# A change to a kernel

A Trainium2 kernel in raw Bass. Each change is traced through the code before it is run; then its result is given, and at the end why.

## The inputs

From the reference program:

~~~python
D_MODEL = 1024
BATCH = 1
SEQ = 512
DEPTH = 2
GRID_W = 64
CTX_LEN = 256
CONV_W = 512
CONV_K = 31
CONV_GROUPS = 8
RWKV_W = D_MODEL - CONV_W
HEAD = 64
N_HEADS = RWKV_W // HEAD
DECAY_RANK = 64
ICLR_RANK = 64
GATE_RANK = 160
SHIFT_K = 3
CONV_IN = 2 * CONV_W
RWKV_IN = 3 * RWKV_W + DECAY_RANK + ICLR_RANK + GATE_RANK
IN_COLS = CONV_IN + RWKV_IN
D_FF = -(-8 * D_MODEL // (3 * 256)) * 256
RMS_EPS = 1e-6
LN_EPS = 1e-5
GN_EPS = 64e-5
DECAY_SCALE = 0.606531
DEPTH_2 = 1
HEAD_DIM = 64
GQA_HEADS = 8
GQA_KV_HEADS = 2
GQA_GROUP = GQA_HEADS // GQA_KV_HEADS
DIFF_HEADS = 4
DIFF_V_DIM = 2 * HEAD_DIM
MIX_WIDTH = GQA_HEADS * HEAD_DIM + DIFF_HEADS * DIFF_V_DIM
A_Q_COLS = GQA_HEADS * HEAD_DIM
A_KV_COLS = GQA_KV_HEADS * HEAD_DIM
B_QK_COLS = DIFF_HEADS * 2 * HEAD_DIM
B_V_COLS = DIFF_HEADS * DIFF_V_DIM
QKV_COLS = A_Q_COLS + 2 * A_KV_COLS + 2 * B_QK_COLS + B_V_COLS
Q_BLOCK = 128
ROPE_THETA = 10000.0
N_EXPERTS = 32
TOP_K = 4
D_FF_2 = D_MODEL
SWIGLU_LIMIT = 7.0
def setup_inputs(seed=0):
    out = dict(first_inputs(seed))
    for name, value in second_inputs(seed + 1).items():
        if name != "x":
            out[name + "_2"] = value
    return out
def setup_inputs(seed=0):
    import zlib
    import numpy as np
    out = dict(_drawn_inputs(seed))
    spreads = {}
    factors = {'norm1_g': 3.325,
     'norm2_g': 4.054,
     'conv_b': 4.714,
     'cnorm_g': 6.199,
     'cnorm_b': 6.209,
     'decay_up': 3.767,
     'gn_g': 7.01,
     'gn_b': 6.611,
     'g_attn_2': 4.298,
     'gqa_q_norm_2': 8.0,
     'gqa_k_norm_2': 8.0,
     'diff_lambda_2': 2.799,
     'diff_subln_2': 3.944,
     'b_router_2': 17.981,
     'b_in_2': 8.0,
     'b_out_2': 25.687,
     'g_ffn_2': 2.785}
    for name, (base, spread) in spreads.items():
        noise = np.random.default_rng([zlib.crc32(name.encode()), seed]).standard_normal(out[name].shape)
        drawn = base * np.exp(spread * noise) if base else spread * noise
        out[name] = __import__('jax').numpy.asarray(drawn.astype(out[name].dtype))
    for name, factor in factors.items():
        out[name] = (out[name] * factor).astype(out[name].dtype)
    return out
~~~

## The kernel

This version passes the check below. Parts that the changes do not touch are left out, as marked.

~~~python
import numpy as np
from contextlib import ExitStack, contextmanager
import concourse.bass as bass
from concourse import mybir
F32 = mybir.dt.float32
U32, I32, F32R = mybir.dt.uint32, mybir.dt.int32, mybir.dt.float32r
ALU = mybir.AluOpType
ACT = mybir.ActivationFunctionType
AX_X = mybir.AxisListType.X
P = 128
DM = 1024
KT = DM // P
SEQ, CTX = 512, 256
GRID_W, GRID_R = 64, 8
GAP = 15
XO = CTX + GAP
W = XO + SEQ
# ... lines 18 to 27 left out
TK, TQ = KEYS // P, SEQ // P
NE, TOPK, CAP = 32, 4, P
# ... lines 30 to 86 left out
class Counts:
# ... lines 88 to 91 left out
    def next(self, sem, more=1):
        self.seen[sem] = self.seen.get(sem, 0) + more
        return self.value(sem, self.seen[sem])
    def skip(self, sem, more=1):
        self.seen[sem] = self.seen.get(sem, 0) + more
# ... lines 97 to 112 left out
        for sem in set(self.seen) | set(per):
# ... lines 114 to 116 left out
class Results:
# ... lines 118 to 124 left out
    def place(self, owner):
        j = self.pair(owner)
        stands = self.last.get(j, (None, 0))
        self.last[j] = (owner, self.n[owner])
        return (j,) + stands
# ... lines 130 to 144 left out
def build(nc, ins, out):
    ctx = ExitStack()
    with ctx:
        def sb(name, cols, parts=P):
            return ctx.enter_context(nc.sbuf_tensor(name, [parts, cols], F32))[:, :]
# ... lines 150 to 153 left out
        def sem(name):
            return ctx.enter_context(nc.semaphore(name))
        xt = sb("xt", KT * W).rearrange("p (k w) -> p k w", k=KT)
        ht, ht_low = (t.rearrange("p (k w) -> p k w", k=KT) for t in sb_split("ht", KT * W))
# ... lines 158 to 176 left out
        act_ff = work[:, 0:FT * (SEQ + CTX)].rearrange("p (k w) -> p k w", k=FT)
# ... lines 178 to 180 left out
        rec = work[:, zoff:zoff + 21 * 512 + 64]
        def wide(i, n=1):
# ... lines 183 to 188 stand in the diff
            assert at[0] <= work.shape[1], at[0]
            return work[:, at[0] - n:at[0]]
# ... lines 191 to 215 left out
        slots_ht = [[t.rearrange("p k w -> p (k w)")[:, SLOT * i:SLOT * i + SLOT] for i in range(2)] for t in (ht, ht_low)]
# ... lines 217 to 228 left out
        expv, rank_j, place = (carve(TQ * TOPK).rearrange("p (t j) -> p t j", t=TQ) for _ in range(3))
# ... lines 230 to 241 left out
        def Cn(name, rows=P):
            o, c = COFF[name]
            return con[0:rows, o:o + c]
# ... lines 245 to 247 left out
        ident = Cn("ident")
        id64 = Cn("id64")
# ... lines 250 to 254 left out
        ready = {o: sem(f"product_ready_{o}") for o in ("dve", "act")}
        freed = {o: sem(f"product_read_{o}") for o in ("dve", "act")}
        dve_chain = sem("dve_chain")
        cond_ready = sem("cond_ready")
        cond_spread = sem("cond_spread")
        modulated = sem("modulated")
# ... lines 261 to 266 stand in the diff
        raw_used = sem("raw_used")
        shifted = sem("shifted")
# ... lines 269 to 376 left out
            turn(r, NE - 1, last=True)
        def xs(t):
# ... lines 379 to 384 stand in the diff
            return t.rearrange("p (c r) -> p r c", r=GRID_R) if layer == 1 else t.rearrange("p (r c) -> p r c", c=GRID_W)
        def natural(t):
            return t.rearrange("p (r c) -> p r c", c=GRID_W)
        def halves(j):
            return psum[:, 2 * j, :], psum[:, 2 * j + 1, 0:CTX]
# ... lines 390 to 413 left out
        spare = xt.rearrange("p k w -> p (k w)")
# ... lines 415 to 437 left out
        def _(sp):
# ... lines 439 to 442 left out
            for s in range(RING):
                sp.dma_start(ring[:, s, :], stream[s]).then_inc(slot_loaded[s], 16)
                if s == 0:
                    for k in range(KT):
                        sp.dma_start(xs(xt[:, k, :]), ins["x_cm"][:, k, :]).then_inc(x_in, 16)
                        sp.dma_start(cs(xt[:, k, :]), ins["ctx_cm"][:, k, :]).then_inc(x_in, 16)
# ... lines 449 to 497 left out
        def _(pool):
# ... lines 499 to 501 left out
            for layer in range(2):
                pool.wait_ge(x_updated, 2 * layer + 1)
# ... lines 504 to 509 left out
            pool.dma_start(cs(xt), ins["ctx2_cm"]).then_inc(ctx2_in, 16)
# ... lines 511 to 535 left out
            def scatter(n):
# ... lines 537 to 541 left out
                pool.indirect_dma_start(sum_rows, tokens_of(n), y_sel, None, compute_op=ALU.add).then_inc(scattered, 16)
# ... lines 543 to 561 left out
        def _(pe):
# ... lines 563 to 567 left out
            def matmul(*args, **kwargs):
                mm = pe.matmul(*args, **kwargs)
                if used_up[0]:
                    mm.then_inc(slot_used, used_up[0])
                    used_up[0] = 0
                return mm
# ... lines 574 to 578 left out
            def product(owner, terms, with_ctx=True, rows=P, used=0, with_x=True):
                j, stands, n_stands = banks.place(owner)
                if stands:
                    pe.wait_ge(freed[stands], n_stands)
                px, pc = halves(j)
                n = len(terms)
                for i, (lhs, rhs) in enumerate(terms):
                    if with_x:
                        mm = matmul(px[0:rows], lhs, xs(rhs), start=(i == 0), stop=(i == n - 1))
                if with_ctx:
                    for i, (lhs, rhs) in enumerate(terms):
                        mm = matmul(pc[0:rows], lhs, cs(rhs), start=(i == 0), stop=(i == n - 1))
                mm.then_inc(ready[owner], 1)
                used_up[0] += used
            def mod_slot(wide):
                wt = take_slot().rearrange("p (k c) -> p k c", k=KT)
                j, stands, n_stands = banks.place("act")
                if stands:
                    pe.wait_ge(freed[stands], n_stands)
# ... lines 598 to 603 left out
            def mod_turn(q, rows):
                pe.wait_ge(freed["act"], row_filled[0])
                j, stands, n_stands = banks.place("act")
                if stands:
                    pe.wait_ge(freed[stands], n_stands)
                for k in range(KT):
                    mm = matmul(psum[:, 2 * j, 2 * k:2 * k + 2], rows[:, q % 2, 128 * k:128 * k + 128], Cn("quarters"), start=True, stop=True)
                mm.then_inc(ready["act"], 1)
            def by_tile(owner, terms, signal, with_ctx=True, used=0):
                j, stands, n_stands = banks.place(owner)
                if stands:
                    pe.wait_ge(freed[stands], n_stands)
                for k, (lhs, rhs) in enumerate(terms):
                    pe.wait_ge(signal, w.next(signal))
                    for f, b in parts(with_ctx):
# ... lines 619 to 626 stand in the diff
                for step, n, h in input_steps(layer):
                    if step == "mod":
# ... lines 629 to 633 left out
                    if step == "key":
                        if h:
                            pe.wait_ge(kk_sq, w.next(kk_sq))
                            product("dve", [(Cn("head_sum"), rs)])
# ... lines 638 to 643 left out
                    if n == 0:
                        by_tile(owner, [(wt[:, k, a:b], ht[:, k, :]) for k in range(KT)], h_ready)
                        continue
                    product(owner, [(wt[:, k, a:b], ht[:, k, :]) for k in range(KT)], rows=b - a,
                            used=int(h == (1 if n < 16 or n >= 20 else 2 if n < 19 else 0)))
            def group_norm(base, with_ctx):
                for t in range(4):
                    product("dve", [(Cn("head_mean"), ht[:, base + t, :])], with_ctx)
                for t in range(4):
                    pe.wait_ge(sq_grp, w.next(sq_grp))
                    product("act", [(Cn("head_mean"), scr[:, t, :])], with_ctx)
            def conv_norm(layer):
                pe.wait_ge(conv_out, layer + 1)
                for t in range(4):
                    if t >= 2:
                        pe.wait_ge(conv_centred, 4 * layer + t - 1)
                    for f, b in parts(layer == 0):
                        mm = matmul(halves(t % 2)[b], Cn("head_mean"), f(ht[:, t, :]), start=True, stop=True)
                    mm.then_inc(conv_mean, 1)
                for t in range(4):
# ... lines 664 to 667 left out
                    for f, b in parts(layer == 0):
# ... lines 669 to 805 left out
            def mix_out(gup, with_ctx):
# ... lines 807 to 810 left out
                for t in range(4):
                    j, stands, n_stands = banks.place("dve")
                    if stands:
                        pe.wait_ge(freed[stands], n_stands)
# ... lines 815 to 834 left out
            def split_product(owner, h, w_low, with_ctx, first):
                j, stands, n_stands = banks.place(owner)
                if stands:
                    pe.wait_ge(freed[stands], n_stands)
                pe.wait_ge(weights_split, w.next(weights_split))
                for k in range(KT):
                    if first:
                        pe.wait_ge(input_split, w.next(input_split))
                    for f, b in parts(with_ctx):
                        dst = halves(j)[b]
# ... lines 845 to 849 left out
            def feed_forward(with_ctx):
                w.skip(h_ready, KT)
# ... lines 852 to 858 left out
                for t in range(4):
                    parts = [take_slot().rearrange("p (k c) -> p k c", k=KT) for _ in range(3)]
                    for h in range(2):
                        j, stands, n_stands = banks.place("dve")
                        if stands:
                            pe.wait_ge(freed[stands], n_stands)
                        px, pc = halves(j)
                        dsts = ((px, CTX, 768), (pc, 0, CTX))[:2 if with_ctx else 1]
                        for dst, a, b in dsts:
                            for k in range(FT):
                                mm = matmul(dst, parts[k // 8][:, k % 8, 128 * h:128 * h + 128], act_ff[:, k, a:b],
# ... lines 870 to 876 left out
            for q in range(2):
                for _ in range(4):
# ... lines 879 to 885 stand in the diff
                pe.wait_ge(state, w.next(state))
                recurrence(lora, layer)
# ... lines 888 to 897 stand in the diff
                if slot < 8:
                    for _ in range(2):
                        mod_slot(cond_wide_2[:, 0])
            def qkv():
                pe.wait_ge(cond_spread, w.next(cond_spread))
                for n, cols in enumerate((256, 256, 128)):
                    wt = take_slot().rearrange("p (k c) -> p k c", k=KT)
                    for t in range(TK):
                        j, stands, n_stands = banks.place("act")
                        if stands:
                            pe.wait_ge(freed[stands], n_stands)
                        c = P * t if t < 2 else XO + P * (t - 2)
                        for k in range(KT):
                            if n == 0 and t == 0:
                                pe.wait_ge(h_ready, w.next(h_ready))
                            mm = matmul(psum[:, 2 * j, 0:cols], ht[:, k, c:c + P], wt[:, k, 0:cols], start=(k == 0), stop=(k == KT - 1))
# ... lines 914 to 916 left out
                for t in range(7):
                    wt = take_slot().rearrange("p (k c) -> p k c", k=KT)
                    for h in range(2):
                        product("act", [(wt[:, k, 128 * h:128 * h + 128], ht[:, k, :]) for k in range(KT)],
                                with_ctx=t in (0, 5, 6), used=h)
                    mods_after(3 + t)
                for t in range(6):
                    pe.wait_ge(head_sq, w.next(head_sq))
                    j, stands, n_stands = banks.place("act")
                    if stands:
                        pe.wait_ge(freed[stands], n_stands)
                    mm = matmul(psum[:, 2 * j, :], Cn("head_mean"), sq_buf[:, t, CTX:KEYS], start=True, stop=True)
                    if t < 2:
                        mm = matmul(psum[:, 2 * j + 1, 0:CTX], Cn("head_mean"), sq_buf[:, t, 0:CTX], start=True, stop=True)
                    mm.then_inc(ready["act"], 1)
                for t in range(14):
                    if t < 6:
                        pe.wait_ge(qk_normed, w.next(qk_normed))
                    j, stands, n_stands = banks.place("dve")
                    if stands:
                        pe.wait_ge(freed[stands], n_stands)
                    src = k_buf[:, t, CTX:KEYS] if t < 2 else q_buf[:, t - 2, :] if t < 10 else k_buf[:, t - 8, CTX:KEYS]
                    matmul(psum[:, 2 * j, :], C2("rot"), src, start=True, stop=True).then_inc(ready["dve"], 1)
            def attention():
                pe.wait_ge(roped, w.next(roped, 14))
                turned = {}
                for step, n in attention_steps():
                    head, qt, maps = GROUPS[n]
                    if step == "scores":
                        for kind, tile, key, r in maps:
                            j, stands, n_stands = banks.place("act")
                            if stands:
                                pe.wait_ge(freed[stands], n_stands)
# ... lines 950 to 953 left out
                    elif step == "turn_over":
                        pe.wait_ge(prob_ready, w.next(prob_ready))
                        j, stands, n_stands = banks.place("act")
                        if stands:
                            pe.wait_ge(freed[stands], n_stands)
# ... lines 959 to 963 left out
                    else:
                        pe.wait_ge(freed["act"], turned[n])
                        j, stands, n_stands = banks.place("act")
                        if stands:
                            pe.wait_ge(freed[stands], n_stands)
# ... lines 969 to 974 left out
                for t in range(4):
                    pe.wait_ge(head_sq, w.next(head_sq))
                    j, stands, n_stands = banks.place("act")
                    if stands:
                        pe.wait_ge(freed[stands], n_stands)
                    matmul(psum[:, 2 * j, :], Cn("mean_dm"), q_buf[:, t, :], start=True, stop=True).then_inc(ready["act"], 1)
            def routing():
                misc = take_slot()
                for t in range(TQ):
                    j, stands, n_stands = banks.place("dve")
                    if stands:
                        pe.wait_ge(freed[stands], n_stands)
# ... lines 987 to 992 left out
                for t in range(TQ):
                    j, stands, n_stands = banks.place("act")
                    if stands:
                        pe.wait_ge(freed[stands], n_stands)
# ... lines 997 to 1000 left out
                for t in range(TQ + 1):
                    j, stands, n_stands = banks.place("dve")
                    if stands:
                        pe.wait_ge(freed[stands], n_stands)
# ... lines 1005 to 1008 left out
                j, stands, n_stands = banks.place("dve")
                if stands:
                    pe.wait_ge(freed[stands], n_stands)
# ... lines 1012 to 1015 left out
                for t in range(TQ):
                    j, stands, n_stands = banks.place("act")
                    if stands:
                        pe.wait_ge(freed[stands], n_stands)
# ... lines 1020 to 1077 left out
            def experts(r):
# ... lines 1079 to 1091 left out
                per = {one_hot_ready: 1, hidden_read: 1, act_high_ready: 1, gathered: 16, y_ready: 1, x_high_ready: 1, x_low_ready: 1,
                       act_ready: 1}
                expert_turns(r, turn, lambda n: w.loop(pe, [n], per))
# ... lines 1095 to 1105 stand in the diff
            experts(0)
            pe.wait_ge(rank_ready, 1)
# ... lines 1108 to 1118 left out
            for k in range(KT):
                mm = pe.matmul(psum[:, 0, :], Cn("mean_dm"), xs(ht[:, k, :]), start=(k == 0), stop=(k == KT - 1))
            mm.then_inc(fin_ms, 1)
            pe.wait_ge(fin_x, KT)
            for t in range(TQ):
                for k in range(KT):
                    mm = pe.transpose(psum[:, 2 * t + k // 4, P * (k % 4):P * (k % 4) + P], xt[:, k, XO + P * t:XO + P * t + P], ident)
                mm.then_inc(fin_tok, 1)
        @block.vector
        def _(dve):
# ... lines 1129 to 1131 left out
            def modulation(layer, q0, q1):
# ... lines 1133 to 1136 left out
                tt(flat, flat, V(f"ada_b{layer}", KT * q0, n).rearrange("p (k c) -> p k c", c=1).to_broadcast([P, n, 2]), ALU.add
# ... lines 1138 to 1140 left out
                norm_g = V(f"norm{1 + h}{layer}", 0, 8).rearrange("p (k c) -> p k c", c=1).to_broadcast([P, KT, 2])
                stt(g[:, h], m[:, 3 * h + 1], 1.0, norm_g, ALU.add, ALU.mult).then_inc(modulated, 1)
                dve.wait_ge(modulated, w.next(modulated))
            def spread_conditions(blocks, wide):
                dve.memset(wide, 0.0).then_inc(dve_chain, 1)
                dve.wait_ge(dve_chain, w.next(dve_chain))
                for i, b in enumerate(blocks):
# ... lines 1148 to 1153 stand in the diff
                for k in range(KT):
                    if final:
                        stt(xs(xt[:, k, :]), xs(xt[:, k, :]), V(final, k), xs(rs), ALU.mult, ALU.mult).then_inc(x_tile, 1)
                        continue
                    for f, b in parts(with_ctx):
                        ins = stt(f(ht[:, k, :]), f(xt[:, k, :]), gain[layer % 2][:, which, k, b:b + 1], f(rs), ALU.mult, ALU.mult)
                    ins.then_inc(normed, 1)
                if final:
                    dve.wait_ge(x_tile, w.next(x_tile, KT))
            def clear_pads():
                dve.memset(zp, 0.0)
                dve.memset(tmp, 0.0).then_inc(zeroed, 1)
                dve.wait_ge(zeroed, w.next(zeroed))
            def gated_value(layer, c):
                j = banks.pair("dve")
                dve.wait_ge(ready["dve"], banks.n["dve"])
                px, pc = halves(j)
                dve.wait_ge(freed["act"], gate_read[c])
                z = zp[:, c, GAP:GAP + W]
                tt(grid(xs(z), layer), natural(px), grid(xs(kk[:, c, :]), layer), ALU.mult)
                tt(cs(z), pc, cs(kk[:, c, :]), ALU.mult).then_inc(freed["dve"], 1)
                if c % 2:
                    dve.wait_ge(freed["dve"], banks.n["dve"])
            def conv_taps(layer, first, last):
                for i in range(first, last):
# ... lines 1179 to 1181 left out
                    if k:
                        dve.wait_ge(conv_tap, w.seen[conv_tap] - i + before + 1)
                        ins = stt(ht[:, c, a:W] if k == TAPS - 1 else acc, src, wt, acc, ALU.mult, ALU.add)
                    else:
                        ins = ts(acc, src, wt, V(f"conv_b{layer}", c), ALU.mult, ALU.add)
                    ins.then_inc(conv_tap, 1)
                    w.skip(conv_tap)
            def token_shift(layer, n):
# ... lines 1190 to 1198 left out
                stt(dst, src[:, 0:W], tap(0), dst, ALU.mult, ALU.add).then_inc(dve_chain, 1)
                dve.wait_ge(dve_chain, w.next(dve_chain))
                stt(dst, src[:, 2:2 + W], tap(2), dst, ALU.mult, ALU.add).then_inc(raw_used, 1)
# ... lines 1202 to 1277 left out
            def recurrence(layer):
# ... lines 1279 to 1296 left out
                def halves_of_tangents(j):
                    dve.wait_ge(read_of["rate"], c0 + 2 * j + 2)
                    ts(R_th, R_th, 0.5, 0.5, ALU.mult, ALU.add).then_inc(r_half, 1)
# ... lines 1300 to 1304 left out
                def sums_of_decays(i):
                    for g in range(2):
                        dve.tensor_tensor_scan(R_li[:, g].rearrange("p k c -> p (k c)"), Cn("scan")[:, 0:256], decay(i, g).rearrange("p k c -> p (k c)"),
                                               0.0, ALU.mult, ALU.add).then_inc(dve_chain, 1)
# ... lines 1309 to 1314 left out
                    tt(R_li[:, 1], R_lx[:, 1], decay(i, 1), ALU.add).then_inc(r_cum, 1)
                def keys(i):
                    for g in range(2):
                        tt(R_bh[:, g], at(kk, i, g), rate(i, g), ALU.mult)
                    for g in range(2):
                        stt(R_kh[:, g], rate(i, g), -1.0, k_a, ALU.add, ALU.mult).then_inc(dve_chain, 1)
                    chained(2)
                    for g in range(2):
                        stt(R_kh[:, g], R_kh[:, g], 1.0, at(rkv[:, 4:8, :], i, g), ALU.add, ALU.mult).then_inc(dve_chain, 1)
# ... lines 1324 to 1379 left out
                def new_state(i):
# ... lines 1381 to 1384 left out
                    tt(R_s, R_s, ps, ALU.add).then_inc(read_of["s"], 1)
# ... lines 1386 to 1429 left out
            def mix_out(layer):
# ... lines 1431 to 1434 left out
                for t in range(4):
                    j = banks.pair("dve")
                    dve.wait_ge(ready["dve"], banks.n["dve"])
                    for f, b in parts(layer == 0):
                        ins = tt(f(scr[:, t, :]), halves(j)[b], f(v[:, t, :]), ALU.mult)
# ... lines 1440 to 1442 left out
                    for f, b in parts(layer == 0):
                        ins = tt(f(scr[:, t, :]), f(scr[:, t, :]), f(ht[:, 4 + t, :]), ALU.add)
                    ins.then_inc(dve_chain, 1)
                dve.wait_ge(dve_chain, w.next(dve_chain, 4))
                for t in range(4):
                    j = banks.pair("dve")
                    dve.wait_ge(ready["dve"], banks.n["dve"])
# ... lines 1450 to 1456 stand in the diff
                    px, pc = halves(j)
                    x = xs(xt[:, k, :])
                    if permuted and layer == 1:
                        x = x.rearrange("p (r c) -> p c r", c=GRID_W)
                        px = px.rearrange("p (c r) -> p c r", r=GRID_R)
                    ins = stt(x, px, mod[layer % 2][:, gate, k, 0:1], x, ALU.mult, ALU.add)
                    if with_ctx:
                        c = cs(xt[:, k, :])
                        ins = stt(c, pc, mod[layer % 2][:, gate, k, 1:2], c, ALU.mult, ALU.add)
# ... lines 1466 to 1471 stand in the diff
                slot0 = FF_SLOT[layer]
                n0 = dict(banks.n)
                products = [("act", "act", "dve", "dve")[i % 4] for i in range(2 * FT)]
                def split_weights(i):
# ... lines 1476 to 1484 left out
                    w.skip(weights_split)
                split_weights(0)
                split_weights(1)
                for k in range(KT):
                    dve.wait_ge(h_ready, w.next(h_ready))
                    for f, b in parts(with_ctx):
                        ins = dve.tensor_copy(f(ht_high[:, k, :]), f(ht[:, k, :]))
                    ins.then_inc(dve_chain, 1)
                    dve.wait_ge(dve_chain, w.next(dve_chain))
                    for f, b in parts(with_ctx):
                        ins = tt(f(ht_low[:, k, :]), f(ht[:, k, :]), f(ht_high[:, k, :]).bitcast(F32), ALU.subtract)
                    ins.then_inc(input_split, 1)
                for i, owner in enumerate(products):
                    j = banks.pair(owner)
                    if owner == "dve":
                        n = i // 4 * 2 + i % 2
                        dve.wait_ge(ready["dve"], banks.n["dve"])
                        px, pc = halves(j)
                        dve.wait_ge(freed["act"], banks.n["act"] - 1 + i % 2)
                        s = silu_ff[:, n % 4, :]
                        ins = tt(act_ff[:, n, CTX:768], px, s[:, CTX:768], ALU.mult)
                        if with_ctx:
                            ins = tt(act_ff[:, n, 0:CTX], pc, s[:, 0:CTX], ALU.mult)
# ... lines 1508 to 1510 left out
            def updated():
                dve.memset(mark, 0.0).then_inc(x_updated, 1)
                dve.wait_ge(x_updated, w.next(x_updated))
            dve.wait_ge(consts_in, 32)
            dve.memset(xt[:, :, CTX:XO], 0.0).then_inc(dve_chain, 1)
# ... lines 1516 to 1523 left out
            for layer in range(2):
# ... lines 1525 to 1527 left out
                else:
                    for _ in range(2 * 5):
# ... lines 1530 to 1535 stand in the diff
                input_projection(layer)
                modulation(layer, 2, 6)
                modulation(layer + 1, 0, 2)
                dve.wait_ge(spilled, 16 * (layer + 1))
                dve.memset(R_s, 0.0).then_inc(state, 1)
                dve.wait_ge(state, w.next(state))
                recurrence(layer)
# ... lines 1543 to 1553 stand in the diff
                v = C2("lam").rearrange("p (a b c) -> p a b c", a=2, b=2)
                prod = rope_tmp[:, 0:2 * 64].rearrange("p (a c) -> p a c", a=2)
                tt(prod, v[:, :, 0, :], v[:, :, 1, :], ALU.mult).then_inc(dve_chain, 1)
                dve.wait_ge(dve_chain, w.next(dve_chain))
                dve.tensor_reduce(lam[:, 0:2], prod, AX_X, ALU.add).then_inc(lam_ready, 1)
                dve.wait_ge(lam_ready, w.next(lam_ready))
                dve.wait_ge(lam_exp, w.next(lam_exp))
                stt(lam[:, 4:5], lam[:, 3:4], -LAMBDA_INIT, lam[:, 2:3], ALU.add, ALU.subtract).then_inc(dve_chain, 1)
# ... lines 1562 to 1564 left out
            def norm_and_rope():
# ... lines 1566 to 1569 left out
                for t in range(6):
                    dve.wait_ge(gstd, w.next(gstd))
                    dst, a = (k_buf[:, t, :], 0) if t < 2 else (q_buf[:, t - 2, :], CTX)
                    stt(dst, dst, V("k_norm" if t < 2 else "q_norm"), sq_buf[:, t, a:KEYS], ALU.mult, ALU.mult).then_inc(qk_normed, 1)
                dve.wait_ge(qk_normed, w.next(qk_normed, 6))
                for t in range(14):
                    j = banks.pair("dve")
                    dve.wait_ge(ready["dve"], banks.n["dve"])
                    dst = k_buf[:, t, CTX:KEYS] if t < 2 else q_buf[:, t - 2, :] if t < 10 else k_buf[:, t - 8, CTX:KEYS]
# ... lines 1579 to 1581 left out
                    tt(dst, dst, rope_tmp, ALU.add).then_inc(roped, 1)
                    dve.wait_ge(roped, w.next(roped))
            def attention():
                numbers, n_map = [], 0
                def finish(n):
# ... lines 1587 to 1599 left out
                    stt(a, prob[:, (first + 1) % 6, :], row_inv[:, first + 1:first + 2], a, ALU.mult, ALU.add).then_inc(prob_ready, 1)
# ... lines 1601 to 1631 left out
            def routing():
                for t in range(TQ):
                    j = banks.pair("dve")
                    dve.wait_ge(ready["dve"], banks.n["dve"])
                    tt(logit[:, t, :], psum[:, 2 * j, 0:NE], C2("b_router"), ALU.add).then_inc(freed["dve"], 1)
# ... lines 1637 to 1656 left out
                dve.tensor_reduce(picked, hot.rearrange("p t j e -> p t e j"), AX_X, ALU.add).then_inc(gates_ready, 1)
                dve.wait_ge(gates_ready, w.next(gates_ready))
                dve.wait_ge(top_exp, w.next(top_exp))
                dve.tensor_reduce(esum, expv, AX_X, ALU.add).then_inc(dve_chain, 1)
# ... lines 1661 to 1671 left out
                dve.tensor_reduce(gates, hot_gate.rearrange("p t j e -> p t e j"), AX_X, ALU.add).then_inc(gates_ready, 1)
# ... lines 1673 to 1679 left out
                dve.tensor_reduce(rank_j, hot_rank, AX_X, ALU.add).then_inc(dve_chain, 1)
                dve.wait_ge(dve_chain, w.next(dve_chain))
                stt(place.bitcast(U32), rank_j, float(NE), picks, ALU.mult, ALU.add).then_inc(places_ready, 1)
# ... lines 1683 to 1718 left out
            def experts(r):
                def turn(r, e, last=False):
# ... lines 1721 to 1732 left out
                    stt(lin, lin, 1.0, glu, ALU.add, ALU.mult).then_inc(dve_chain, 1)
# ... lines 1734 to 1750 left out
            dve.wait_ge(con2_in, 16)
            dve.wait_ge(ctx2_in, 16)
# ... lines 1753 to 1763 stand in the diff
            experts(0)
            over = dve.alloc_register("over_dve")
# ... lines 1766 to 1769 left out
            for k in range(KT):
                dve.wait_ge(fin_sum, k + 1)
                x = xs(xt[:, k, :])
                ins = stt(x, psum[:, k, :], mod[0][:, 5, k, 0:1], x, ALU.mult, ALU.add)
            ins.then_inc(fin_chain, 1)
            dve.wait_ge(fin_chain, 1)
            tt(xs(ht), xs(xt), xs(xt), ALU.mult).then_inc(fin_sq, 1)
            dve.wait_ge(fin_std, 1)
            for k in range(KT):
                stt(xs(xt[:, k, :]), xs(xt[:, k, :]), V("final2", k), xs(rs), ALU.mult, ALU.mult).then_inc(fin_x, 1)
# ... lines 1780 to 1783 left out
        def _(act):
# ... lines 1785 to 1790 left out
                fn(rows[:, q % 2, 256 * i:256 * i + 256], psum[:, 2 * j, 0:256], ACT.Copy).then_inc(freed["act"], 1)
            def mod_turn(block_n, q):
# ... lines 1793 to 1805 stand in the diff
                act.wait_ge(ready["act"], banks.n["act"])
                for f, b in parts(with_ctx):
                    ins = fn(f(rs), halves(j)[b], ACT.Ln, bias=EPS)
                ins.then_inc(freed["act"], 1)
                act.wait_ge(freed["act"], banks.n["act"])
                for f, b in parts(with_ctx):
                    ins = fn(f(rs), f(rs), ACT.Exp, scale=-0.5)
                ins.then_inc(std_ready, 1)
                for k in range(0 if final else KT):
                    act.wait_ge(normed, w.next(normed))
                    for f, b in parts(with_ctx):
                        ins = fn(f(ht[:, k, :]), f(ht[:, k, :]), ACT.Identity, bias=mod[layer % 2][:, shift, k, b:b + 1])
                    ins.then_inc(h_ready, 1)
            def gate_sigmoid(layer, c):
                j = banks.pair("act")
                act.wait_ge(ready["act"], banks.n["act"])
                px, pc = halves(j)
                g = kk[:, c, :]
                fn(grid(xs(g), layer), natural(px), ACT.Sigmoid)
                fn(cs(g), pc, ACT.Sigmoid).then_inc(freed["act"], 1)
            def raw_column(layer, n):
                j = banks.pair("act")
                act.wait_ge(ready["act"], banks.n["act"])
                px, pc = halves(j)
# ... lines 1830 to 1834 left out
                fn(grid(xs(dst), layer), natural(px[0:rows]), ACT.Copy)
                fn(cs(dst), pc[0:rows], ACT.Copy).then_inc(freed["act"], 1)
# ... lines 1837 to 1841 left out
            def key_norm():
                banks.pair("dve")
                act.wait_ge(freed["dve"], banks.n["dve"])
                for f, b in parts(True):
# ... lines 1846 to 1851 left out
            def input_projection(layer):
                for step, n, h in input_steps(layer):
                    if step == "key":
                        if h:
                            key_norm()
                        else:
                            act.wait_ge(kk_raw, w.next(kk_raw))
                            fn(rs, kk[:, n, :], ACT.Square).then_inc(kk_sq, 1)
# ... lines 1860 to 1969 left out
            def feed_forward(with_ctx):
                for t in range(FT // 2):
                    for h in range(2):
# ... lines 1973 to 1975 left out
                        px, pc = halves(j)
# ... lines 1977 to 1979 left out
                        ins = fn(s[:, CTX:768], px, ACT.Silu)
                        if with_ctx:
                            ins = fn(s[:, 0:CTX], pc, ACT.Silu)
# ... lines 1983 to 1987 left out
                fn(condv[b], V(f"cond{b}", 0, 16).rearrange("p (k c) -> p k c", k=KT), ACT.Silu).then_inc(cond_ready, 1)
            for q in range(2):
# ... lines 1990 to 1999 stand in the diff
                group_norm(4, layer == 0, GN_EPS)
                for t in range(4):
                    act.wait_ge(grp_normed, w.next(grp_normed))
                    for f, b in parts(layer == 0):
                        ins = fn(f(ht[:, 4 + t, :]), f(ht[:, 4 + t, :]), ACT.Identity, bias=V(f"gn_b{layer}", t), scale=V(f"gn_g{layer}", t))
# ... lines 2005 to 2016 stand in the diff
                if slot < 8:
                    for i in range(2 * slot, 2 * slot + 2):
                        mod_part(row_2, 2 + i // 4, i % 4)
            def projections():
# ... lines 2021 to 2027 left out
                for t in range(14):
                    j = banks.pair("act")
                    act.wait_ge(ready["act"], banks.n["act"])
                    px, pc = halves(j)
                    keys = t < 2 or t >= 10
                    dst = k_buf[:, t if t < 2 else t - 8, CTX:KEYS] if keys else q_buf[:, t - 2, :]
                    fn(dst, px, ACT.Copy)
                    if keys:
                        ins = fn(k_buf[:, t if t < 2 else t - 8, 0:CTX], pc, ACT.Copy)
                    if t < 6:
                        fn(sq_buf[:, t, CTX:KEYS], px, ACT.Square)
                        if t < 2:
                            fn(sq_buf[:, t, 0:CTX], pc, ACT.Square)
# ... lines 2041 to 2047 left out
                for t in range(6):
                    j = banks.pair("act")
                    act.wait_ge(ready["act"], banks.n["act"])
                    px, pc = halves(j)
                    ins = fn(sq_buf[:, t, CTX:KEYS], px, ACT.Ln, bias=EPS)
                    if t < 2:
                        ins = fn(sq_buf[:, t, 0:CTX], pc, ACT.Ln, bias=EPS)
# ... lines 2055 to 2061 left out
            def attention():
                n_map = [0]
                for step, n in attention_steps():
# ... lines 2065 to 2080 left out
                    else:
                        j = banks.pair("act")
                        act.wait_ge(ready["act"], banks.n["act"])
                        if head < 8:
                            r = slice(64 * (head % 2), 64 * (head % 2) + 64)
                            fn(xs(ht[r, head // 2, :]), psum[r, 2 * j, :], ACT.Copy).then_inc(freed["act"], 1)
                        else:
                            fn(xs(ht[:, 4 + head - 8, :]), psum[:, 2 * j, :], ACT.Copy)
                            fn(q_buf[:, head - 8, :], psum[:, 2 * j, :], ACT.Square).then_inc(head_sq, 1)
# ... lines 2090 to 2158 left out
                act_high_part()
                gated_rows()
# ... lines 2161 to 2172 stand in the diff
            over = act.alloc_register("over_act")
            act.reg_load(over, flag[0:1, 0:1].bitcast(mybir.dt.int32))
# ... lines 2175 to 2178 left out
            fn(xs(rs), psum[:, 0, :], ACT.Ln, bias=EPS).then_inc(fin_log, 1)
            act.wait_ge(fin_log, 1)
            fn(xs(rs), xs(rs), ACT.Exp, scale=-0.5).then_inc(fin_std, 1)
def constants():
# ... lines 2183 to 2189 left out
    put("mean_dm", 1.0 / DM)
# ... lines 2191 to 2328 left out
    ins = {n: nc.dram_tensor(n, a.shape, F32, kind="ExternalInput").ap() for n, a in arrays.items()}
# ... lines 2330 to 2333 left out
~~~

## The check

Each version is built for the chip and then run in the instruction-level simulator with its race detector on. The run must end, and the outputs must be finite and agree with the reference within bounds. A version can fail by a data race, a semaphore race, a deadlock, NaN or inf, wrong values, a read of memory that it has not written, or a refusal by the build. The simulator fills memory that was never written with NaN and refuses most reads of bytes that still belong to an earlier tile.

## Change 1, to the kernel above

~~~diff
--- before.py
+++ after.py
@@ -183,6 +183,8 @@
             return rec[:, 512 * i:512 * (i + n)]
         sq_mix = work[:, 0:KT * W].rearrange("p (k w) -> p k w", k=KT)
         sq_attn = work[:, KT * W:2 * KT * W].rearrange("p (k w) -> p k w", k=KT)
+        sums_of = {"ht": [ht[:, i, :] for i in range(3)], "mix": [sq_mix[:, i, :] for i in range(3)],
+                   "attn": [sq_attn[:, i, :] for i in range(3)]}
         at = [0]
         def carve(n):
             at[0] += n
@@ -261,6 +263,7 @@
         x_updated = sem("x_updated")
         sq_act = sem("squares_act")
         x_tile = sem("x_tile")
+        sq_added = sem("squares_added")
         std_ready = sem("std_ready")
         normed = sem("normed")
         h_ready = sem("h_ready")
@@ -379,6 +382,8 @@
             return t[..., XO:XO + SEQ]
         def cs(t):
             return t[..., 0:CTX]
+        def whole(with_ctx):
+            return (lambda t: t) if with_ctx else xs
         def parts(with_ctx):
             return ((xs, 0), (cs, 1)) if with_ctx else ((xs, 0),)
         def grid(t, layer):
@@ -619,8 +624,18 @@
                         mm = matmul(halves(j)[b], lhs, f(rhs), start=(k == 0), stop=(k == KT - 1))
                 mm.then_inc(ready[owner], 1)
                 used_up[0] += used
-            def mean_square(with_ctx, squares):
-                by_tile("act", [(Cn("mean_dm"), squares[:, k, :]) for k in range(KT)], sq_act, with_ctx)
+            def mean_square(with_ctx, place):
+                pe.wait_ge(sq_added, w.next(sq_added, KT - 1))
+                j, stands, n_stands = banks.place("act")
+                if stands:
+                    pe.wait_ge(freed[stands], n_stands)
+                px, pc = halves(j)
+                total = sums_of[place][0]
+                if with_ctx:
+                    matmul(pc, Cn("mean_dm"), cs(total), start=True, stop=True)
+                for c in (0, CTX):
+                    mm = matmul(px[:, c:c + CTX], Cn("mean_dm"), xs(total)[:, c:c + CTX], start=True, stop=True)
+                mm.then_inc(ready["act"], 1)
             def input_projection(layer):
                 if layer == 1:
                     pe.wait_ge(cond_spread, w.next(cond_spread))
@@ -879,7 +894,7 @@
                     mod_slot(cond_wide[:, 0])
                 mod_turn(q, row)
             for layer in range(2):
-                mean_square(True, ht)
+                mean_square(True, "ht")
                 input_projection(layer)
                 lora, gup = take_slot(), take_slot()
                 pe.wait_ge(lo_tanh, w.next(lo_tanh))
@@ -888,10 +903,10 @@
                 group_norm(4, layer == 0)
                 mix_out(gup, layer == 0)
                 output_projection(layer == 0)
-                mean_square(layer == 0, sq_mix)
+                mean_square(layer == 0, "mix")
                 feed_forward(layer == 0)
             else:
-                mean_square(False, ht)
+                mean_square(False, "ht")
             def mods_after(slot):
                 if slot % 2 == 0 and 2 <= slot:
                     mod_turn(slot // 2 + 1, row_2)
@@ -1095,11 +1110,11 @@
                 act_split()
                 expert_out(r, NE, 0)
                 flush(pe.transpose(psum[:, 0, 0:P], ident, ident))
-            mean_square(True, ht)
+            mean_square(True, "ht")
             qkv()
             attention()
             output_projection_2()
-            mean_square(False, sq_attn)
+            mean_square(False, "attn")
             routing()
             assert slot[0] == MIX_SLOTS - 1
             pe.wait_ge(bias_split, 1)
@@ -1148,6 +1163,12 @@
                     ins = dve.tensor_copy(wide[:, i, :, 0:2], condv[b])
                 ins.then_inc(cond_spread, 1)
                 dve.wait_ge(cond_spread, w.next(cond_spread))
+            def add_square(k, place, with_ctx):
+                total, *squares = sums_of[place]
+                f = whole(with_ctx)
+                dve.wait_ge(sq_act, w.next(sq_act, 2 if k == 1 else 1))
+                tt(f(total), f(total), f(squares[k % 2]), ALU.add).then_inc(sq_added, 1)
+                dve.wait_ge(sq_added, w.next(sq_added))
             def norm(which, layer, with_ctx, final=None):
                 banks.pair("act")
                 dve.wait_ge(std_ready, w.next(std_ready))
@@ -1450,7 +1471,7 @@
                     for f, b in parts(layer == 0):
                         ins = tt(f(ht[:, 4 + t, :]), halves(j)[b], f(scr[:, t, :]), ALU.mult)
                     ins.then_inc(freed["dve"], 1)
-            def add_gated(gate, layer, with_ctx, permuted):
+            def add_gated(gate, layer, with_ctx, permuted, place):
                 for k in range(KT):
                     j = banks.pair("dve")
                     dve.wait_ge(ready["dve"], banks.n["dve"])
@@ -1466,6 +1487,9 @@
                     ins.then_inc(freed["dve"], 1)
                     dve.wait_ge(freed["dve"], banks.n["dve"])
                     dve.sem_inc(x_tile, 1)
+                    if k >= 2:
+                        add_square(k - 1, place, with_ctx)
+                add_square(KT - 1, place, with_ctx)
                 w.skip(x_tile, KT)
             def feed_forward(layer):
                 with_ctx = layer == 0
@@ -1530,6 +1554,8 @@
                         banks.pair("act")
                 clear_pads()
                 if layer == 0:
+                    for k in range(1, KT):
+                        add_square(k, "ht", True)
                     modulation(0, 0, 2)
                 norm(0, layer, True)
                 w.skip(h_ready, KT)
@@ -1543,11 +1569,11 @@
                 group_norm(4, layer == 0)
                 mix_out(layer)
                 dve.wait_ge(restored, 16 * (layer + 1))
-                add_gated(2, layer, layer == 0, True)
+                add_gated(2, layer, layer == 0, True, "mix")
                 updated()
                 norm(1, layer, layer == 0)
                 feed_forward(layer)
-                add_gated(5, layer, layer == 0, False)
+                add_gated(5, layer, layer == 0, False, "ht")
             updated()
             norm(0, 1, False, "final1")
             def lambdas():
@@ -1753,11 +1779,13 @@
             updated()
             lambdas()
             spread_conditions((1,), cond_wide_2)
+            for k in range(1, KT):
+                add_square(k, "ht", True)
             norm(0, 2, True)
             norm_and_rope()
             attention()
             modulation(2, 2, 6)
-            add_gated(2, 2, False, False)
+            add_gated(2, 2, False, False, "attn")
             updated()
             norm(1, 2, False)
             routing()
@@ -1793,13 +1821,19 @@
                 j = banks.pair("act")
                 act.wait_ge(ready["act"], banks.n["act"])
                 fn(mod[block_n % 2][:, q].rearrange("p k c -> p (k c)"), psum[:, 2 * j, 0:16], ACT.Copy).then_inc(freed["act"], 1)
-            def norm(shift, layer, with_ctx, squares, final=False, by_tile=True, modulations=0):
+            def squares(place, with_ctx, by_tile=True):
+                total, *temps = sums_of[place]
+                f = whole(with_ctx)
                 for k in range(KT):
                     if by_tile:
                         act.wait_ge(x_tile, w.next(x_tile))
-                    for f, b in parts(with_ctx):
-                        ins = fn(f(squares[:, k, :]), f(xt[:, k, :]), ACT.Square)
-                    ins.then_inc(sq_act, 1)
+                    if k >= 3:
+                        act.wait_ge(sq_added, w.next(sq_added))
+                    fn(f(temps[k % 2] if k else total), f(xt[:, k, :]), ACT.Square).then_inc(sq_act, 1)
+                w.skip(sq_added, 2)
+            def norm(shift, layer, with_ctx, place=None, final=False, modulations=0):
+                if place:
+                    squares(place, with_ctx)
                 if modulations:
                     act.wait_ge(modulated, w.next(modulated, modulations))
                 j = banks.pair("act")
@@ -1990,10 +2024,11 @@
                 for i in range(4):
                     mod_part(row, q, i)
                 mod_turn(0, q)
+                if q == 0:
+                    act.wait_ge(x_updated, 1)
+                    squares("ht", True, by_tile=False)
             for layer in range(2):
-                if layer == 0:
-                    act.wait_ge(x_updated, 1)
-                norm(0, layer, True, ht, by_tile=layer > 0, modulations=1 + layer)
+                norm(0, layer, True, "ht" if layer else None, modulations=1 + layer)
                 act.wait_ge(zeroed, w.next(zeroed))
                 input_projection(layer)
                 recurrence(layer)
@@ -2005,12 +2040,12 @@
                     ins.then_inc(y_scaled, 1)
                 for _ in range(8 + 8):
                     banks.pair("dve")
-                norm(3, layer, layer == 0, sq_mix)
+                norm(3, layer, layer == 0, "mix")
                 feed_forward(layer == 0)
                 for _ in range(8):
                     banks.pair("dve")
             else:
-                norm(0, 1, False, ht, final=True)
+                norm(0, 1, False, "ht", final=True)
             def mods_after(slot):
                 if slot % 2 == 0 and 2 <= slot:
                     mod_turn(2, slot // 2 + 1)
@@ -2161,12 +2196,12 @@
             act.wait_ge(ctx2_in, 16)
             act.wait_ge(lam_ready, w.next(lam_ready))
             fn(lam[:, 2:4], lam[:, 0:2], ACT.Exp).then_inc(lam_exp, 1)
-            norm(0, 2, True, ht, modulations=2)
+            norm(0, 2, True, "ht", modulations=2)
             projections()
             attention()
             for _ in range(8):
                 banks.pair("dve")
-            norm(3, 2, False, sq_attn)
+            norm(3, 2, False, "attn")
             routing()
             experts(0)
             act.wait_ge(rank_ready, 1)
~~~

### Trace

1. The diff, in order.
- `sums_of` names three tiles per place: `ht[:,0..2]`, `sq_mix[:,0..2]` and `sq_attn[:,0..2]`. The first is a running total, the other two are temporaries. No bytes are allocated.
- One semaphore, `sq_added`, is new.
- `whole(with_ctx)` is the full 783 columns, or `xs`.
- PE `mean_square` waits for `sq_added` by 7, then multiplies the total once: one context matmul and two 256-column halves.
- DVE `add_square` is new. It is called in `add_gated`, before `norm(0, 0)` and before `norm(0, 2)`.
- ACT `squares` is split out of `norm`. The first call moves between the q=0 and q=1 modulation turns.
- The call sites change accordingly.

2. Tile parity. ACT writes `f(temps[k % 2] if k else total)`: k=0 the total, k=1 temps[1], k=2 temps[0], k=3 temps[1], k=7 temps[1]. DVE reads `squares[k % 2]` from the same list tail: k=1 temps[1], k=2 temps[0], k=7 temps[1]. The indices agree.

3. Are the temporaries reused too early? ACT waits on `sq_added` from k=3. At k=3 it waits for 1, so add 1, which read temps[1], is done. At k=4 it waits for 2 (temps[0] read), and at k=7 for 5, which covers add 5's read of temps[1]. That makes five waits, and `w.skip(sq_added, 2)` brings the count to 7. DVE performs adds 1 to 7, so the next round starts at base 7 for ACT, DVE and PE (`KT - 1`).

4. Read after write on DVE. `add_square(1)` waits for two increments of `sq_act`, covering the total and temps[1]. Each later call waits for one, so eight are taken against eight made. Each add is followed by a wait on its own increment. That supplies the semaphore which the Trainium skill's VectorE page says a same-engine read-after-write needs.

5. Deadlock in `add_gated`? At k=0 and 1 DVE raises `x_tile` to 1 and 2. At k=2 it raises it to 3 and then waits for square 1, which needs only `x_tile` 2. ACT k=3 needs `x_tile` 4 and add 1; add 1 was made at DVE k=2. At DVE k=7, add 6 needs square 6, which needs `x_tile` 7 and add 4, both earlier. The call after the loop needs square 7, which needs `x_tile` 8 and add 5. Every wait points backwards, and PE feeds the products without waiting for the adds until `mean_square`.

6. First round. DVE runs `clear_pads`, then adds 1 to 7, then `modulation(0, 0, 2)`. ACT runs `squares` after `mod_turn(0, 0)`, with only `x_updated` and `sq_added` to wait for. Could DVE reach `x_updated` 1 only after ACT's q=1 turns? The lines between the xt memset and the layer loop are left out. The printed `modulation` call comes after the adds, and the pad clearing waits only for itself. No printed line gives a dependency on q=1.

7. Is something in ht still read while q=1 runs? PE at q=1 reads `cond_wide` and `row`, whose declarations are left out. `input_steps` holds `"mod"` steps inside `input_projection`, where ht is the live moving operand, and the same buffers serve the modulation there. A home in ht tiles 0 to 2 would already clobber the projection input. The printed structure argues against the overlap, without showing the address.

8. Does the wider `whole` touch new bytes? It reads the gap columns 256:271 of xt. They are cleared by `dve.memset(xt[:, :, CTX:XO], 0.0)` ahead of the layers. Does the restore keep them? `spilled` and `restored` are awaited at `16 * (layer + 1)`, one DMA per layer. That fits a whole-xt copy better than separate context and sequence parts. The DMA lines themselves are left out. `add_gated`'s writes go to `xs` and `cs` only, and `pool.dma_start(cs(xt), ...)` also misses the gap.

9. Who reads the gap of the totals? PE takes `cs(total)` and `xs(total)` only, so gap values never reach the mean. The gap of temps and total is written by ACT with `whole` before DVE reads it with the same `with_ctx`. The pairs include: layer 0 mix True/True; gate 5 of layer 0 True with ACT `norm(0, 1, True, "ht")`; gate 5 of layer 1 False with the final norm False; attn False/False. PE's flags match all of them. Gap bytes left in ht are squares of zero, and the printed matmul inputs skip them.

10. PE operands. `px[:, c:c+256]` with `xs(total)[:, c:c+256]` for c=0 and 256 covers 512 columns of one bank. Both matmuls have `start=True`. Does the second damage the first? The Trainium skill's PSUM page says that `first_mm` clears bits, not data, and nothing accumulates afterwards, so the first half stays. The context goes to the other bank. The increment is on the last matmul, and the skill's TensorE page states that matmuls complete in program order. ACT therefore reads finished banks. `freed[stands]` is awaited as before.

11. Is the total overwritten while PE reads it? DVE `norm` writes ht tiles only after `std_ready`. That follows ACT's Ln, which follows `ready["act"]` from the last matmul. The next `squares` on ACT is later in its stream than that same wait, and PE's wait for seven adds also orders all temp reads before it. For `work`, the three tiles are a prefix of the eight written before, apart from gap columns inside that same span.

12. Final norm and third block. DVE's `norm(..., "final1")` raises `x_tile` eight times, and ACT's `norm(0, 2, True, "ht", modulations=2)` takes eight. ACT computes `lam_exp` before its squares; DVE passes `lambdas` and `spread_conditions` before its adds. ACT's k=3 wait thus meets a DVE that no longer needs ACT beyond squares 0 to 2. ACT waits for `ctx2_in` before reading the context. In layer 0 `place` is None, so the squares are not repeated, and `x_tile` is left untouched by `by_tile=False`.

13. Names and banks. The ACT function `squares` replaces a parameter whose uses were all in the replaced lines. The carved `place` is shadowed only inside functions. `banks` calls keep their order on all three engines. DVE's adds use fp32 SBUF tiles, and the values sum to the same mean up to rounding.

14. Weighing. No count, parity or flag disagrees. The riskiest new access is ACT's early write of ht tiles between the two modulation turns; `"mod"` steps running beside a live ht speak for its safety. Second is the gap read of xt, covered by the memset and the single-DMA restore. The forecast is that the version passes, with residual doubt on unprinted placements.

Verdict before the run: it passes the check (chance of passing: 84 in 100).

### Result

The version passed the check.

## Why change 1 passed

A near version deadlocked:

~~~text
DeadlockException: Deadlock detected!
simulate(): machine quiescent with 16 timeline(s) still parked — deadlock:
  core 0 I-19392: parked on SemWait { wait: SyncWait { sync_type: semaphore, id: 119, ant_name: Some("squares_added"), wait_mode: sem_ge_imm, wait_value: Some(42), wait_reg: None }, receive_overhead_ns: 12 }
  core 0 I-28157: parked on SemWait { wait: SyncWait { sync_type: semaphore, id: 117, ant_name: Some("squares_act"), wait_mode: sem_ge_imm, wait_value: Some(42), wait_reg: None }, receive_overhead_ns: 7 }
[cut]
~~~

From that version to this one:

~~~diff
--- before.py
+++ after.py
@@ -1176,6 +1176,4 @@
                     if final:
                         stt(xs(xt[:, k, :]), xs(xt[:, k, :]), V(final, k), xs(rs), ALU.mult, ALU.mult).then_inc(x_tile, 1)
-                        if k >= 2:
-                            add_square(k - 1, "ht", True)
                         continue
                     for f, b in parts(with_ctx):
@@ -1183,5 +1181,4 @@
                     ins.then_inc(normed, 1)
                 if final:
-                    add_square(KT - 1, "ht", True)
                     dve.wait_ge(x_tile, w.next(x_tile, KT))
             def clear_pads():
@@ -1783,4 +1780,6 @@
             lambdas()
             spread_conditions((1,), cond_wide_2)
+            for k in range(1, KT):
+                add_square(k, "ht", True)
             norm(0, 2, True)
             norm_and_rope()
~~~

The easiest place to break was the third block's square sum, where DVE and ACT wait on each other. ACT reaches `norm(0, 2, True, "ht", modulations=2)` only after `act.wait_ge(ctx2_in, 16)` and `act.wait_ge(lam_ready, w.next(lam_ready))`, and DVE raises `lam_ready` inside `lambdas()`. This version therefore runs `for k in range(1, KT): add_square(k, "ht", True)` after `lambdas()` and `spread_conditions((1,), cond_wide_2)`.

The near version called `add_square(k - 1, "ht", True)` inside the final `norm`, ahead of `lambdas()`. Five earlier rounds give 40 squares, and `add_square(1)` takes two more, so DVE parks on `squares_act` 42. ACT cannot make squares 0 and 1 of that round, because it needs `lam_ready` from the parked DVE. The other parked wait, `squares_added` 42, is 5 × 7 + 7: likely PE's `mean_square` for the same round. ACT's own wait is cut from the message, so whether it stood at `ctx2_in` or `lam_ready` is not shown.

The deciding rule comes from the code: each engine's waits run in its program order, and a wait placed ahead of the work its setter needs cannot be met.

On a chip. No chip run of this version is shown, and a pass in the simulator leaves that open.

The trace in hindsight. The forecast was right. Step 12 decided it: "ACT computes `lam_exp` before its squares; DVE passes `lambdas` and `spread_conditions` before its adds" is the order the near version broke. One detail of step 12 is false: DVE "no longer needs ACT beyond squares 0 to 2". ACT's wait at k=3 is met by add 1, which needs squares 0 and 1 only, and DVE's later adds still need squares up to 7.

Steps 3 and 5 recount correctly. Steps 6, 7 and 8 rested on left-out lines: the path to `x_updated` 1, the homes of `row` and `cond_wide`, and the spill and restore. The pass shows that none of these made the run fail in the simulator. Step 14 ranked the early ht write and the gap above the ordering around `lambdas()`.

To carry over. When a change makes one engine wait for another's per-tile results earlier in its stream, list what the other engine must pass before producing the first one, and check that none of it is signalled by the waiting engine later in its own order.
